# A change to a kernel

A Trainium2 kernel in raw Bass. Each change is traced through the code before it is run; then its result is given, and at the end why.

## The inputs

From the reference program:

~~~python
D_MODEL = 1024
BATCH = 1
SEQ = 256
DEPTH = 4
CTX_LEN = 256
GRID_W = 64
N_MIXERS = 3
WIDTH = D_MODEL
POOL_WINDOWS = (2, 4, 8, 16)
N_POOL_GROUPS = 4
POOL_GROUP = WIDTH // N_POOL_GROUPS
HEAD_DIM = 64
N_HEADS = WIDTH // HEAD_DIM
WIN_ROWS_MAX = 8
WIN_COLS = 16
CONV_WIDTH = 3
EPS = 1e-6
N_POOL_LAYERS = (DEPTH + 2) // 3
N_NA_LAYERS = (DEPTH + 1) // 3
N_CONV_LAYERS = DEPTH // 3
DEPTH_2 = 2
CHUNK = 64
D_HEAD = 64
QBLOCK = 128
ROPE_THETA = 10000.0
A_HEADS = 4
A_DV = 2 * D_HEAD
B_HEADS = 8
B_LOOKBACK = 8
B_BAND = (B_LOOKBACK + 1) * CHUNK
B_MAX_REL = 256
B_REL_SIZE = CHUNK + B_MAX_REL
C_HEADS = 4
C_DV = 2 * D_HEAD
N_BRANCH = 3
D_FF = 2816
A_QK = A_HEADS * 2 * D_HEAD
A_V = A_HEADS * A_DV
B_QKV = B_HEADS * D_HEAD
C_QK = C_HEADS * D_HEAD
C_V = C_HEADS * C_DV
SPLITS = (A_QK, A_QK, A_V, B_QKV, B_QKV, B_QKV, C_QK, C_QK, C_V, C_V, N_BRANCH * D_MODEL)
IN_COLS = sum(SPLITS)
_drawn_inputs = setup_inputs
def setup_inputs(seed=0):
    out = dict(first_inputs(seed))
    for name, value in second_inputs(seed + 1).items():
        if name != "x":
            out[name + "_2"] = value
    return out
def setup_inputs(seed=0):
    import zlib
    import numpy as np
    out = dict(_drawn_inputs(seed))
    spreads = {}
    factors = {'norm_g': 2.746,
     'na_rpb': 8.0,
     'conv_db': 8.0,
     'ffn1_norm_2': 3.905,
     'a_q_norm_2': 7.157,
     'a_k_norm_2': 6.998,
     'a_lambda_k1_2': 3.426,
     'a_subln_2': 13.165,
     'b_q_norm_2': 8.0,
     'b_k_norm_2': 8.0,
     'c_out_norm_2': 6.845,
     'ffn2_norm_2': 3.981,
     'b_rel_bias_2': 3.465}
    for name, (base, spread) in spreads.items():
        noise = np.random.default_rng([zlib.crc32(name.encode()), seed]).standard_normal(out[name].shape)
        drawn = base * np.exp(spread * noise) if base else spread * noise
        out[name] = __import__('jax').numpy.asarray(drawn.astype(out[name].dtype))
    for name, factor in factors.items():
        out[name] = (out[name] * factor).astype(out[name].dtype)
    return out
~~~

## The kernel

This version passes the check below. Parts that the changes do not touch are left out, as marked.

~~~python
from contextlib import ExitStack
import concourse.bass as bass
from concourse import mybir
F32 = mybir.dt.float32
F32R = mybir.dt.float32r
ALU = mybir.AluOpType
ACT = mybir.ActivationFunctionType
AX = mybir.AxisListType
P = 128
D = 1024
SEQ = 256
NT = SEQ // P
KC = D // P
EPS = 1e-6
DEPTH = 4
HD = 64
GRID_W = 64
NA_HEADS = 16
RPB_C = 31
RPB_HEAD = 15 * RPB_C
LAYERS = 2
FF = 2816
FFB = 352
IN_COLS = 7680
REL_HEAD = 320
REL_ROW = 8 * REL_HEAD
MASKED = -1.0e30
LAM_INIT = (0.8 - 0.6, 0.8 - 0.6 * 0.7408182206817179)
RAW_SLOTS = 8
SPLIT_SLOTS = 4
SLOT = 1024
ADA_GROUPS = DEPTH * 6 * 4
C_COND, C_FFN1, C_MIX, C_FFN2, C_PSCALE, C_DW, C_DB, C_ADAB, C_NORMG = 0, 16, 32, 48, 64, 80, 104, 112, 208
NCOL = 240
AQ, AK, AV, BQ, BK, BV, CQ, CK, CV, CG, GATES = 0, 512, 1024, 1536, 2048, 2560, 3072, 3328, 3584, 4096, 4608
NA_COLS, NA_CTX, CTX_RES = 4096, 8192, 12288
POOL_COLS = 2048
ZT, ZT_ROW, CONV_Y = 8192, SEQ + 2, 8192 + 8 * (SEQ + 2)
NA_ROW = 7680
REL_PITCH = 3072
PLAN = [("ada", ADA_GROUPS, 24), ("p0_in", 16, 4), ("p0_grp", 2, 2), ("p0_out", 8, 2), ("na_in", 32, 8), ("na_out", 8, 2),
        ("cv_in", 32, 8), ("cv_out", 8, 2), ("p3_in", 16, 4), ("p3_grp", 2, 2), ("p3_out", 8, 2)]
for _l in range(LAYERS):
    PLAN += [(f"f1_in{_l}", 64, 16), (f"f1_down{_l}", 22, 2), (f"mix_in{_l}", 60, 15), (f"br0{_l}", 4, 2), (f"br1{_l}", 4, 2),
             (f"br2{_l}", 4, 2), (f"mix_out{_l}", 8, 2), (f"f2_in{_l}", 64, 16), (f"f2_down{_l}", 22, 2)]
G0, B0, GN = {}, {}, {}
# ... lines 47 to 50 left out
GROUPS = _g
def group_size(g):
    return 2 * FFB if any(G0[s] <= g < G0[s] + GN[s] for s in G0 if s[:4] in ("f1_i", "f2_i")) else SLOT
SIZES = [group_size(g) for g in range(GROUPS)]
class Signal:
    def __init__(self, sem, name, marks):
        self.sem, self.name, self.n, self.marks = sem, name, 0, marks
    def one(self, what):
        self.n += 1
        self.marks[self.name, what] = self.n
        return 1
    def count(self, what):
        return self.marks.get((self.name, what), 1)
def on(base, step, i):
    return base if i is None else i * step + base
def free(ap, dims, at=0):
    return bass.AP(ap.tensor, ap.offset + at, [list(ap.ap[0])] + [list(d) for d in dims])
def program(nc, I, out, marks):
    na_rows = nc.dram_tensor("na_rows", (GRID_W, NA_ROW), F32, kind="Internal").ap()
    rel_rows = nc.dram_tensor("rel_rows", (LAYERS, P, REL_PITCH), F32, kind="Internal").ap()
    with ExitStack() as ctx:
        def sb(name, shape, dt=F32):
            return ctx.enter_context(nc.sbuf_tensor(name, shape, dt))
        def sem(name):
            return ctx.enter_context(nc.semaphore(name))
        raw = sb("raw", [P, RAW_SLOTS, SLOT])
# ... lines 77 to 80 left out
        full = sb("full", [P, 2048])
        x_res = sb("x_res", [P, NT, D])
        proj = sb("proj", [P, NT * IN_COLS])
        bias = sb("bias", [P, 3072])
        qt = sb("qt", [P, 24, SEQ])
        pt = sb("pt", [P, 2048])
# ... lines 87 to 89 left out
        cols = sb("cols", [P, NCOL])
        mods = sb("mods", [P, DEPTH * 24, 2])
        gains = sb("gains", [P, DEPTH, 2, KC])
        cond = sb("cond", [P, 2, KC])
# ... lines 94 to 96 left out
        stat = sb("stat", [P, 64])
        rstat = sb("rstat", [P, 64])
        eps = sb("eps", [P, 1])
        where = nc.lookup_mloc(qt).addr
        xt_hi.append(nc.alloc_sbuf_tensor_at("xt_hi_ctx", [P, KC, SEQ], F32R, offset=where))
        xt_lo.append(nc.alloc_sbuf_tensor_at("xt_lo_ctx", [P, KC, SEQ], F32R, offset=where + KC * SEQ * 4))
        ps = ctx.enter_context(nc.psum_tensor("ps", [P, 8, 512], F32))
        raw_in = [sem(f"raw_in{s}") for s in range(RAW_SLOTS)]
        hi_done = sem("hi_done")
        lo_done = sem("lo_done")
        group_used = sem("group_used")
        acc_free = [sem("acc_free0"), sem("acc_free1")]
# ... lines 109 to 114 left out
        pe_done, act_done, dve_done = sem("pe_done"), sem("act_done"), sem("dve_done")
        pe_s, act_s, dve_s = (Signal(x, n, marks) for x, n in ((pe_done, "pe"), (act_done, "act"), (dve_done, "dve")))
        def reads(b, i=None):
            return on(b // 2 + 2, 1, i)
        def end_of(stage):
            return G0[stage] + GN[stage] - 1
        def pj(col, n, width, t=None, at=0, p0=0, p1=P):
            base = proj[p0:p1, 0:1]
            if t is None:
                return free(base, [[width, NT], [1, n]], at + col)
            return free(base, [[1, n]], at + t * width + col)
        block = ctx.enter_context(nc.Block())
        @block.sync
        def _(sp):
            sent = [0]
            def send(src, dst_shape, i=None):
                g = sent[0]
                slot, prev = g % RAW_SLOTS, g - RAW_SLOTS
                if prev >= 0:
                    if prev < ADA_GROUPS:
                        sp.wait_ge(group_used, on(prev + 1, 8, i))
                    else:
                        sp.wait_ge(lo_done, on(prev - ADA_GROUPS + 1, 8, i))
                dst = free(raw[:, slot, 0:1], dst_shape)
                sp.dma_start(dst, src).then_inc(raw_in[slot], 16)
                sent[0] += 1
            def narrow(w, blocks, nw):
                v = w.rearrange("(c p) n -> p c n", p=P)
                def groups(n0, n, i=None):
                    for j in range(n * 4):
                        b = on(n0 + j // 4, 2, i)
                        c = (j % 4) * 2
                        send(v[:, c:c + 2, bass.ds(b * nw, nw)], [[nw, 2], [1, nw]], i)
                first = 2 if sent[0] in (0, ADA_GROUPS) else 0
                if first:
                    groups(0, first)
                k = (blocks - first) // 2
                if k > 1:
                    with sp.Fori(0, k) as i:
                        groups(first, 2, i)
                    sent[0] += 8 * (k - 1)
                elif k:
                    groups(first, 2)
                if (blocks - first) % 2:
                    groups(blocks - 1, 1)
            def wide(w, chunks):
                k = chunks // 8
                if k > 1:
                    with sp.Fori(0, k) as i:
                        for j in range(8):
                            send(w[bass.ds(i * 1024 + j * P, P), :], [[1, D]], i)
                    sent[0] += 8 * (k - 1)
                elif k:
                    for j in range(8):
                        send(w[j * P:(j + 1) * P, :], [[1, D]])
                for j in range(8 * k, chunks):
                    send(w[j * P:(j + 1) * P, :], [[1, D]])
            def pool_weights(j):
                narrow(I["pool_w_in"][j], 4, 512)
                grp = I["pool_w_grp"][j].rearrange("g (c p) n -> p g c n", p=P)
                for h in range(2):
                    send(grp[:, 2 * h:2 * h + 2], [[512, 2], [256, 2], [1, 256]])
                wide(I["pool_w_out"][j], 8)
            for l in range(DEPTH):
                narrow(I["ada_w"][l], 6, 512)
            pool_weights(0)
            narrow(I["na_w_in"][0], 8, 512)
            wide(I["na_w_out"][0], 8)
            narrow(I["conv_w_in"][0], 8, 512)
            wide(I["conv_w_out"][0], 8)
# ... lines 185 to 205 left out
        @block.gpsimd
        def _(pool):
            def low(g, size, i=None):
                pool.wait_ge(hi_done, on(g - ADA_GROUPS + 1, 8, i))
                s = g % SPLIT_SLOTS
                pool.tensor_tensor(w_lo[:, s, 0:size], raw[:, g % RAW_SLOTS, 0:size], w_hi[:, s, 0:size].bitcast(F32),
                                   ALU.subtract).then_inc(lo_done, 1)
            g = ADA_GROUPS
            while g < GROUPS:
                size, n = SIZES[g], 1
                while g + n < GROUPS and SIZES[g + n] == size:
                    n += 1
                if n >= 16:
                    with pool.Fori(0, n // 8) as i:
                        for j in range(8):
                            low(g + j, size, i)
                    g, n = g + n // 8 * 8, n % 8
                for j in range(n):
                    low(g + j, size)
                g += n
        @block.scalar
        def _(act):
            parts = [0]
            def split(n, i=None):
                for _ in range(n):
                    s = parts[0]
                    g = s + ADA_GROUPS
                    if g >= GROUPS:
                        return
                    act.wait_ge(raw_in[g % RAW_SLOTS], on(16 * (g // RAW_SLOTS + 1), 16, i))
                    if s >= SPLIT_SLOTS:
                        act.wait_ge(group_used, on(g - SPLIT_SLOTS + 1, 8, i))
                    act.activation(w_hi[:, s % SPLIT_SLOTS, 0:SIZES[g]], raw[:, g % RAW_SLOTS, 0:SIZES[g]],
                                   ACT.Copy).then_inc(hi_done, 1)
                    parts[0] += 1
# ... lines 241 to 260 left out
                     bass.AP(I["rel"].tensor, l * REL_ROW, [[0, P], [1, REL_PITCH - REL_ROW]]), scratch_in)
            act.wait_ge(dve_done, dve_s.count("cols"))
            act.activation(cond[:], free(cols[:, 0:1], [[8, 2], [1, 8]], C_COND), ACT.Silu).then_inc(act_done, act_s.one("cond"))
            def rms(key, srcs):
                for s, src in enumerate(srcs):
                    for t in range(NT):
                        if s:
                            act.wait_ge(act_done, act_s.count(("ss", key, s - 1, t)))
                        act.activation(full[:, t * D:(t + 1) * D], src(t), ACT.Square,
                                                  accum_out=stat[:, 2 * s + t:2 * s + t + 1]).then_inc(act_done, act_s.one(("ss", key, s, t)))
                act.wait_ge(act_done, act_s.count(("ss", key, len(srcs) - 1, NT - 1)))
                n = 2 * len(srcs)
                act.activation(rstat[:, 0:n], stat[:, 0:n], ACT.Sqrt, bias=eps[:], scale=1.0 / D).then_inc(act_done, act_s.one(("rms", key)))
            def ctx_res(t):
                return free(proj[:, 0:1], [[1, D]], CTX_RES + t * D)
            def high_of_full(key, s, n=4, last=None):
                for k in range(n):
                    act.wait_ge(dve_done, dve_s.count(("full", key, s, k)))
                    if last is not None:
                        act.wait_ge(group_used, last + 1)
                    act.activation(xt_hi[s][:, 2 * k:2 * k + 2, :], free(full[:, 0:1], [[256, 2], [1, 256]], k * 512),
                                              ACT.Copy).then_inc(act_done, act_s.one(("xhi", key, s, k)))
# ... lines 283 to 289 left out
            def pool_layer(name, streams):
                g, b = G0[name + "_in"], B0[name + "_in"]
                for n in range(4):
                    split(4)
                    if n >= 2:
                        act.wait_ge(group_used, g + 4 * n + 3 + 1)
                        for s in range(streams):
                            bk = 4 * s + 2 * ((b + n) % 2)
                            ins = act.activation(pj(D + (n - 2) * 512, 512, POOL_COLS, at=s * 2 * POOL_COLS),
                                                 ps[:, bk:bk + 2, :], ACT.Silu)
                        ins.then_inc(acc_free[(b + n) % 2], 1)
                for s in range(streams):
                    high_of_psum(name + "d", s, 4, last=end_of(name + "_in"))
                split(2)
                for s in range(streams):
                    high_of_full(name + "z", s, last=end_of(name + "_grp"))
                split(8)
# ... lines 307 to 447 left out
                split(4)
                high_of_full(f"m{l}", 0, last=end_of(f"br2{l}"))
                split(8)
            rms("p0", [lambda t: x_res[:, t, :], ctx_res])
            split(4)
            for s in range(2):
                high_of_full("p0", s)
# ... lines 455 to 501 left out
        def _(pe):
            held = {}
            def read_out(bank):
                if bank in held:
                    reader, what = held.pop(bank)
                    pe.wait_ge(reader.sem, reader.count(what))
# ... lines 508 to 512 left out
            def bank_of(b, t):
                return 2 * (b % 2) + t % 2 + 4 * (t // 2)
            def weights(g, i=None):
                pe.wait_ge(lo_done, on(g - ADA_GROUPS + 1, 8, i))
                return g % SPLIT_SLOTS
            def one_block(b, g, nw, tiles, key=None, i=None):
                pe.wait_ge(acc_free[(b - 2) % 2], reads(b - 2, i))
                for k in range(4):
                    s = weights(g + k, i)
                    if key:
                        for st in range(len(tiles) // 2):
                            pe.wait_ge(dve_done, dve_s.count(("xt", key, st, k)))
                    for t in tiles:
                        for c in range(2):
                            last = mm3(ps[:, bank_of(b, t), 0:nw], t, 2 * k + c, w_hi[:, s, c * nw:(c + 1) * nw],
                                       w_lo[:, s, c * nw:(c + 1) * nw], k == 0 and c == 0, k == 3 and c == 1)
                    last.then_inc(group_used, 1)
            def blocks(stage, n, nw, key, tiles=(0, 1)):
                g, b = G0[stage], B0[stage]
                for j in range(2):
                    one_block(b + j, g + 4 * j, nw, tiles, key if j == 0 else None)
                if n >= 6:
                    with pe.Fori(0, n // 2 - 1) as i:
                        for j in range(2):
                            one_block(b + 2 + j, g + 8 + 4 * j, nw, tiles, i=i)
                else:
                    for j in range(2, n // 2 * 2):
                        one_block(b + j, g + 4 * j, nw, tiles)
                if n % 2:
                    one_block(b + n - 1, g + 4 * (n - 1), nw, tiles)
            def wide(stage, key, chunks, tiles=(0, 1), slot0=0):
                g, b = G0[stage], B0[stage]
                pe.wait_ge(acc_free[(b - 2) % 2], reads(b - 2))
                pe.wait_ge(acc_free[(b - 1) % 2], reads(b - 1))
                for k in range(chunks):
                    s = weights(g + k)
                    if k % 2 == 0:
                        for st in range(len(tiles) // 2):
                            pe.wait_ge(dve_done, dve_s.count(("xt", key, st, k // 2)))
                    for t in tiles:
                        for nb in range(2):
                            last = mm3(ps[:, bank_of(b + nb, t), :], t, slot0 + k, w_hi[:, s, nb * 512:(nb + 1) * 512],
                                       w_lo[:, s, nb * 512:(nb + 1) * 512], k == 0, k == chunks - 1)
                    last.then_inc(group_used, 1)
# ... lines 557 to 580 left out
            def pool_layer(name, l, streams):
                tiles = range(2 * streams)
                blocks(name + "_in", 4, 512, name, tiles)
                pe.wait_ge(acc_free[(B0[name + "_in"] + 2) % 2], reads(B0[name + "_in"] + 2))
                pe.wait_ge(acc_free[(B0[name + "_in"] + 3) % 2], reads(B0[name + "_in"] + 3))
                if l:
                    pe.wait_ge(table_in, 16)
                for s in range(streams):
                    for k in range(4):
                        bank = 4 + k
                        read_out(bank)
                        for c in range(2):
                            for t in range(NT):
                                last = pe.matmul(ps[:, bank, c * SEQ:(c + 1) * SEQ],
                                                 pj((2 * k + c) * P, P, POOL_COLS, t=t, at=s * 2 * POOL_COLS),
                                                 free(bias[:, 0:1], [[1, SEQ]], k * 512 + t * SEQ), start=t == 0, stop=t == 1)
                        last.then_inc(pe_done, pe_s.one(("tp", name + "d", s, k)))
                        held[bank] = (dve_s, ("xt", name + "d", s, k))
                if streams > 1:
                    for bank in range(4, 8):
                        read_out(bank)
                g, b = G0[name + "_grp"], B0[name + "_grp"]
                for h in range(2):
                    s = weights(g + h)
                    for st in range(streams):
                        pe.wait_ge(dve_done, dve_s.count(("xt", name + "d", st, 2 * h + 1)))
                    for t in tiles:
                        for pg in range(2):
                            for c in range(2):
                                w = slice(pg * 512 + c * 256, pg * 512 + c * 256 + 256)
                                last = mm3(ps[:, bank_of(b + h, t), pg * 256:pg * 256 + 256], t, 2 * (2 * h + pg) + c,
                                           w_hi[:, s, w], w_lo[:, s, w], c == 0, c == 1)
                    last.then_inc(group_used, 1)
                pe.wait_ge(acc_free[(b) % 2], reads(b))
                pe.wait_ge(acc_free[(b + 1) % 2], reads(b + 1))
                gates(name, streams, l)
                for s in range(streams):
                    for k in range(4):
                        turn(name + "z", s, k, lambda t, c: pj((2 * k + c) * P, P, POOL_COLS, t=t, at=s * 2 * POOL_COLS),
                             (dve_s, ("full", name + "z", s, k)))
                if streams > 1:
                    for bank in range(4, 8):
                        read_out(bank)
                wide(name + "_out", name + "z", 8, tiles)
                if streams > 1:
                    pe.wait_ge(acc_free[(B0[name + "_out"]) % 2], reads(B0[name + "_out"]))
                    pe.wait_ge(acc_free[(B0[name + "_out"] + 1) % 2], reads(B0[name + "_out"] + 1))
            def na_layer():
                g, b = G0["na_in"], B0["na_in"]
                for bank in range(4, 8):
                    read_out(bank)
                for j in range(8):
                    one_block(b + j, g + 4 * j, 512, (0, 1, 2, 3) if 2 <= j < 6 else (0, 1), "na" if j == 0 else None)
                    if j == 1:
                        for k in range(4):
                            pe.wait_ge(dve_done, dve_s.count(("xt", "na", 1, k)))
                pe.wait_ge(acc_free[(b + 6) % 2], reads(b + 6))
                pe.wait_ge(acc_free[(b + 7) % 2], reads(b + 7))
                for k in range(12):
                    if k < 8:
                        src = (lambda t, c: pj((2 * k + c) * P, P, NA_COLS, t=t))
                    else:
# ... lines 643 to 810 left out
            pe.transpose(ps[:, 4, 112:240], proj[:, P:2 * P], ident[:]).then_inc(pe_done, pe_s.one("cols"))
            held[4] = (dve_s, "cols")
            pe.wait_ge(act_done, act_s.count("cond"))
            def ada_block(b, i=None):
                pe.wait_ge(acc_free[(b - 2) % 2], reads(b - 2, i))
                for k in range(4):
                    g = 4 * b + k
                    pe.wait_ge(raw_in[g % RAW_SLOTS], on(16 * (g // RAW_SLOTS + 1), 16, i))
                    for c in range(2):
                        for q in range(4):
                            last = pe.matmul(ps[:, 2 * (b % 2), 2 * q:2 * q + 2],
                                             raw[:, g % RAW_SLOTS, c * 512 + q * P:c * 512 + (q + 1) * P], cond[:, :, 2 * k + c],
                                             start=k + c + q == 0, stop=k + c == 4, skip_group_check=True)
                    last.then_inc(group_used, 1)
            with pe.Fori(0, DEPTH * 3) as i:
                for j in range(2):
                    ada_block(j, i)
            pe.wait_ge(dve_done, dve_s.count(("gains", DEPTH - 1, 1)))
            for s in range(2):
                turn_normed("p0", s)
            for bank in range(4, 8):
# ... lines 832 to 847 left out
        @block.vector
        def _(dve):
            dve.memset(eps[:], EPS).then_inc(acc_free[0], 1)
            dve.memset(stat[:], 0.0).then_inc(acc_free[1], 1)
            dve.wait_ge(small_in, 16 * SMALL)
            dve.wait_ge(pe_done, pe_s.count("cols"))
            dve.tensor_copy(cols[:], ps[:, 4, 0:NCOL]).then_inc(dve_done, dve_s.one("cols"))
            dve.wait_ge(dve_done, dve_s.count("cols"))
            with dve.Fori(0, DEPTH * 3) as i:
                for b in range(2):
                    dve.wait_ge(group_used, on(4 * b + 3 + 1, 8, i))
                    for c in range(2):
                        last = dve.tensor_tensor(mods[:, bass.ds(i * 8 + 4 * b, 4), c], free(ps[:, 2 * b, 0:1], [[2, 4]], c),
                                                 cols[:, bass.ds(i * 8 + 4 * b + C_ADAB, 4)], ALU.add)
                    last.then_inc(acc_free[b], 1)
            dve.wait_ge(acc_free[(22) % 2], reads(22))
            dve.wait_ge(acc_free[(23) % 2], reads(23))
            for l in range(DEPTH):
                for c in range(2):
                    dve.scalar_tensor_tensor(
                        out=gains[:, l, c, :], in0=mods[:, 24 * l + 8:24 * l + 16, c], scalar=1.0,
                        in1=cols[:, C_NORMG + 8 * l:C_NORMG + 8 * l + 8], op0=ALU.add, op1=ALU.mult).then_inc(dve_done, dve_s.one(("gains", l, c)))
            dve.wait_ge(dve_done, dve_s.count(("gains", DEPTH - 1, 1)))
            def normed(key, srcs):
                n = 2 * len(srcs)
                dve.wait_ge(act_done, act_s.count(("rms", key)))
                dve.reciprocal(rstat[:, 0:n], rstat[:, 0:n]).then_inc(dve_done, dve_s.one(("rinv", key)))
                dve.wait_ge(dve_done, dve_s.count(("rinv", key)))
                for s, src in enumerate(srcs):
                    for t in range(NT):
                        dve.tensor_scalar(pj(s * 2048, D, D, t=t), src(t), rstat[:, 2 * s + t:2 * s + t + 1], None,
                                                     ALU.mult).then_inc(dve_done, dve_s.one(("xn", key, s, t)))
# ... lines 880 to 883 left out
            def fulls(key, s, make):
                for k in range(4):
                    dve.wait_ge(pe_done, pe_s.count(("tp", key, s, k)))
                    make(key, s, k)
                    if k:
                        low_of_full(key, s, k - 1)
                low_of_full(key, s, 3)
# ... lines 891 to 898 left out
            def modulated(l):
                return scaled(lambda s, f: gains[:, l, s, f:f + 1], lambda s, f: mods[:, 24 * l + f, s:s + 1])
# ... lines 901 to 903 left out
                dve.tensor_copy(free(full[:, 0:1], [[1, 512]], k * 512), ps[:, 4 + k, :]).then_inc(dve_done, dve_s.one(("full", key, s, k)))
# ... lines 905 to 909 left out
            def pair_of(b, s=0):
                k = 4 * s + 2 * (b % 2)
                return ps[:, k:k + 2, :]
# ... lines 913 to 936 left out
                        dve.tensor_tensor(r, r, free(full[:, 0:1], [[512, 2], [1, 512]], s * 1024), ALU.add).then_inc(dve_done, dve_s.one(("x", stage, s, nb)))
            def pool_layer(name, l, j, streams):
                g, b = G0[name + "_in"], B0[name + "_in"]
                for n in range(2):
                    dve.wait_ge(group_used, g + 4 * n + 3 + 1)
                    for s in range(streams):
                        last = dve.tensor_copy(pj(n * 512, 512, POOL_COLS, at=s * 2 * POOL_COLS), pair_of(b + n, s))
                    last.then_inc(acc_free[(b + n) % 2], 1)
                for s in range(streams):
                    low_of_psum(name + "d", s, 4)
                g2, b2 = G0[name + "_grp"], B0[name + "_grp"]
                for h in range(2):
                    dve.wait_ge(group_used, g2 + h + 1)
                    dve.wait_ge(acc_free[(b + 2 + h) % 2], reads(b + 2 + h))
                    for s in range(streams):
                        at = s * 2 * POOL_COLS
                        last = dve.tensor_tensor(pj(h * 512, 512, POOL_COLS, at=at), pair_of(b2 + h, s),
                                                 pj(D + h * 512, 512, POOL_COLS, at=at), ALU.mult)
                    last.then_inc(acc_free[(b2 + h) % 2], 1)
                gate_rows(name, streams)
                for s in range(streams):
                    fulls(name + "z", s, column(C_PSCALE + 8 * j))
                gated_sum(name + "_out", name, streams)
            def na_layer():
                g, b = G0["na_in"], B0["na_in"]
                for n in range(6):
                    dve.wait_ge(group_used, g + 4 * n + 3 + 1)
                    last = dve.tensor_copy(pj(n * 512, 512, NA_COLS), pair_of(b + n))
                    if n >= 2:
                        last = dve.tensor_copy(pj((n - 2) * 512, 512, 2048, at=NA_CTX), pair_of(b + n, 1))
                    last.then_inc(acc_free[(b + n) % 2], 1)
                for k in range(0, 12, 2):
                    dve.wait_ge(pe_done, pe_s.count(("tp", "naq", 0, k)))
                    dve.tensor_scalar(qt[:, 2 * k:2 * k + 2, :], ps[:, 4 + k % 4, :].rearrange("p (c n) -> p c n", c=2),
# ... lines 971 to 1146 left out
                def weights(n):
                    dve.wait_ge(act_done, act_s.count(("ae", l, n, 1, 1)))
                    m = 8 + (n % 4) * 4
                    dve.reciprocal(rstat[:, m:m + 4], stat[:, m:m + 4]).then_inc(dve_done, dve_s.one(("ar", l, n)))
                    dve.wait_ge(dve_done, dve_s.count(("ar", l, n)))
                    dve.tensor_scalar(rstat[:, m + 2:m + 4], rstat[:, m + 2:m + 4], lam[:, 5:6], None, ALU.mult).then_inc(dve_done, dve_s.one(("alr", l, n)))
                    dve.wait_ge(dve_done, dve_s.count(("alr", l, n)))
                    o = (n % 2) * 1024
                    spans = ((0, P), (P, 3 * P))
                    for t, (a0, a1) in enumerate(spans):
                        e = full[:, o + 384 + a0:o + 384 + a1]
                        last = dve.tensor_scalar(e, e, rstat[:, m + 2 + t:m + 3 + t], None, ALU.mult)
                    last.then_inc(dve_done, dve_s.one(("aw1", l, n)))
                    dve.wait_ge(dve_done, dve_s.count(("aw1", l, n)))
                    for t, (a0, a1) in enumerate(spans):
                        e = full[:, o + a0:o + a1]
                        last = dve.scalar_tensor_tensor(out=e, in0=e, scalar=rstat[:, m + t:m + t + 1],
                                                        in1=full[:, o + 384 + a0:o + 384 + a1], op0=ALU.mult, op1=ALU.add)
                    last.then_inc(dve_done, dve_s.one(("aw", l, n)))
# ... lines 1166 to 1272 left out
            normed("p0", [x_tile, ctx_tile])
            for s in range(2):
                fulls("p0", s, modulated(0))
            pool_layer("p0", 0, 0, 2)
            normed("na", [x_tile, ctx_tile])
            for s in range(2):
                fulls("na", s, modulated(1))
            na_layer()
            normed("cv", [x_tile])
            fulls("cv", 0, modulated(2))
            conv_layer()
            normed("p3", [x_tile])
# ... lines 1285 to 1304 left out
SMALL = 17
USED = ("x", "c", "ctx", "c_ctx", "norm_g", "ada_w", "ada_b", "pool_w_in", "pool_w_grp", "pool_scale", "pool_w_out", "na_w_in",
# ... lines 1307 to 1318 left out
    first = np.clip(c[:P, None] - 8, 0, GRID_W - 16)
# ... lines 1320 to 1332 left out
def kernel(**inputs):
# ... lines 1334 to 1340 left out
    for _ in range(2):
        nc = bacc.Bacc("TRN2", target_bir_lowering=False, num_devices=1)
        aps = {n: nc.dram_tensor(f"in_{n}", a.shape, mybir.dt.from_np(a.dtype), kind="ExternalInput").ap() for n, a in arrays.items()}
        out = nc.dram_tensor("out_0", (1, SEQ, D), F32, kind="ExternalOutput").ap()
# ... lines 1345 to 1348 left out
~~~

## The check

Each version is built for the chip and then run in the instruction-level simulator with its race detector on. The run must end, and the outputs must be finite and agree with the reference within bounds. A version can fail by a data race, a semaphore race, a deadlock, NaN or inf, wrong values, a read of memory that it has not written, or a refusal by the build. The simulator fills memory that was never written with NaN and refuses most reads of bytes that still belong to an earlier tile. The race detector takes semaphore waits and drains, with what follows from them, as order. Queue order serves between TensorE's matmuls and transposes, except in the row-tile case below; on another engine it does not order a compute instruction's write after an earlier compute instruction's read, whatever the distance. It also counts as data races, when nothing orders them, two engines on one PSUM bank and 32-partition quadrant, reads included; two matmuls from different row tiles of one tiling mode into one bank and quadrant; and two Pool instructions in which different Q7 cores both read or both write the same 16 partitions, the cores being counted from each operand's start partition. A wait on an engine's compute instruction covers its earlier compute instructions. Most reads of SBUF or PSUM bytes last written under another tensor's name are refused, padding included.

## Change 1, to the kernel above

~~~diff
--- before.py
+++ after.py
@@ -29,7 +29,10 @@
 RAW_SLOTS = 8
 SPLIT_SLOTS = 4
 SLOT = 1024
-ADA_GROUPS = DEPTH * 6 * 4
+ADA_COLS = 6
+ADA_FIRST = 4
+ADA_BESIDE = {"p0_in": ((4, 5), (6, 7), (8,), (9,)),
+              "na_in": ((10,), (11,), (12, 13), (14, 15), (16, 17), (18, 19), (20, 21), (22, 23))}
 C_COND, C_FFN1, C_MIX, C_FFN2, C_PSCALE, C_DW, C_DB, C_ADAB, C_NORMG = 0, 16, 32, 48, 64, 80, 104, 112, 208
 NCOL = 240
 AQ, AK, AV, BQ, BK, BV, CQ, CK, CV, CG, GATES = 0, 512, 1024, 1536, 2048, 2560, 3072, 3328, 3584, 4096, 4608
@@ -38,7 +41,7 @@
 ZT, ZT_ROW, CONV_Y = 8192, SEQ + 2, 8192 + 8 * (SEQ + 2)
 NA_ROW = 7680
 REL_PITCH = 3072
-PLAN = [("ada", ADA_GROUPS, 24), ("p0_in", 16, 4), ("p0_grp", 2, 2), ("p0_out", 8, 2), ("na_in", 32, 8), ("na_out", 8, 2),
+PLAN = [("p0_in", 16, 4), ("p0_grp", 2, 2), ("p0_out", 8, 2), ("na_in", 32, 8), ("na_out", 8, 2),
         ("cv_in", 32, 8), ("cv_out", 8, 2), ("p3_in", 16, 4), ("p3_grp", 2, 2), ("p3_out", 8, 2)]
 for _l in range(LAYERS):
     PLAN += [(f"f1_in{_l}", 64, 16), (f"f1_down{_l}", 22, 2), (f"mix_in{_l}", 60, 15), (f"br0{_l}", 4, 2), (f"br1{_l}", 4, 2),
@@ -52,6 +55,11 @@
 def group_size(g):
     return 2 * FFB if any(G0[s] <= g < G0[s] + GN[s] for s in G0 if s[:4] in ("f1_i", "f2_i")) else SLOT
 SIZES = [group_size(g) for g in range(GROUPS)]
+def conditions(a):
+    return 2 if a < ADA_COLS + 4 else 1
+def ada_products(a, k=3):
+    before = sum(2 * conditions(x) * (3 if x < ADA_FIRST else 4) for x in range(a))
+    return before + 2 * conditions(a) * (k if a < ADA_FIRST else k + 1)
 class Signal:
     def __init__(self, sem, name, marks):
         self.sem, self.name, self.n, self.marks = sem, name, 0, marks
@@ -97,11 +105,14 @@
         stat = sb("stat", [P, 64])
         rstat = sb("rstat", [P, 64])
         eps = sb("eps", [P, 1])
+        ones = sb("ones", [P, 1])
         where = nc.lookup_mloc(qt).addr
         xt_hi.append(nc.alloc_sbuf_tensor_at("xt_hi_ctx", [P, KC, SEQ], F32R, offset=where))
         xt_lo.append(nc.alloc_sbuf_tensor_at("xt_lo_ctx", [P, KC, SEQ], F32R, offset=where + KC * SEQ * 4))
         ps = ctx.enter_context(nc.psum_tensor("ps", [P, 8, 512], F32))
         raw_in = [sem(f"raw_in{s}") for s in range(RAW_SLOTS)]
+        ada_in = [sem(f"ada_in{k}") for k in range(4)]
+        ada_product, ada_load_used, ada_summed, ada_read = (sem(x) for x in ("ada_product", "ada_load_used", "ada_summed", "ada_read"))
         hi_done = sem("hi_done")
         lo_done = sem("lo_done")
         group_used = sem("group_used")
@@ -116,6 +127,10 @@
         pe_s, act_s, dve_s = (Signal(x, n, marks) for x, n in ((pe_done, "pe"), (act_done, "act"), (dve_done, "dve")))
         def reads(b, i=None):
             return on(b // 2 + 2, 1, i)
+        def ada_slot(k):
+            return (pt[:, 0:1024], pt[:, 1024:2048], bias[:, 2048:3072], free(proj[:, 0:1], [[1, 1024]], 14336))[k]
+        def ada_sum(a, s):
+            return full[:, (a % 2) * 1024 + s * 512:(a % 2) * 1024 + s * 512 + 512]
         def end_of(stage):
             return G0[stage] + GN[stage] - 1
         def pj(col, n, width, t=None, at=0, p0=0, p1=P):
@@ -131,23 +146,36 @@
                 g = sent[0]
                 slot, prev = g % RAW_SLOTS, g - RAW_SLOTS
                 if prev >= 0:
-                    if prev < ADA_GROUPS:
-                        sp.wait_ge(group_used, on(prev + 1, 8, i))
-                    else:
-                        sp.wait_ge(lo_done, on(prev - ADA_GROUPS + 1, 8, i))
+                    sp.wait_ge(lo_done, on(prev + 1, 8, i))
                 dst = free(raw[:, slot, 0:1], dst_shape)
                 sp.dma_start(dst, src).then_inc(raw_in[slot], 16)
                 sent[0] += 1
-            def narrow(w, blocks, nw):
+            def ada_weights(a):
+                v = I["ada_w"][a // ADA_COLS].rearrange("(c p) n -> p c n", p=P)
+                for k in range(4):
+                    if a:
+                        if k == 0 and a - 1 < ADA_FIRST:
+                            sp.wait_ge(ada_load_used, a)
+                        else:
+                            sp.wait_ge(ada_product, ada_products(a - 1, k))
+                    n0 = (a % ADA_COLS) * 512
+                    sp.dma_start(free(ada_slot(k), [[512, 2], [1, 512]]), v[:, 2 * k:2 * k + 2, n0:n0 + 512]).then_inc(ada_in[k], 16)
+            def narrow(w, blocks, nw, beside=None):
                 v = w.rearrange("(c p) n -> p c n", p=P)
                 def groups(n0, n, i=None):
                     for j in range(n * 4):
                         b = on(n0 + j // 4, 2, i)
                         c = (j % 4) * 2
                         send(v[:, c:c + 2, bass.ds(b * nw, nw)], [[nw, 2], [1, nw]], i)
-                first = 2 if sent[0] in (0, ADA_GROUPS) else 0
-                if first:
-                    groups(0, first)
+                if beside:
+                    for n in range(blocks):
+                        groups(n, 1)
+                        if n == 1 and beside[0][0] >= ADA_COLS:
+                            sp.wait_ge(dve_done, dve_s.count(("x", "p0_out", 1, 1)))
+                        for a in (beside[n - 1] if n else ()) + (beside[n] if n == blocks - 1 else ()):
+                            ada_weights(a)
+                    return
+                first = 0
                 k = (blocks - first) // 2
                 if k > 1:
                     with sp.Fori(0, k) as i:
@@ -169,16 +197,16 @@
                         send(w[j * P:(j + 1) * P, :], [[1, D]])
                 for j in range(8 * k, chunks):
                     send(w[j * P:(j + 1) * P, :], [[1, D]])
-            def pool_weights(j):
-                narrow(I["pool_w_in"][j], 4, 512)
+            def pool_weights(j, beside=None):
+                narrow(I["pool_w_in"][j], 4, 512, beside)
                 grp = I["pool_w_grp"][j].rearrange("g (c p) n -> p g c n", p=P)
                 for h in range(2):
                     send(grp[:, 2 * h:2 * h + 2], [[512, 2], [256, 2], [1, 256]])
                 wide(I["pool_w_out"][j], 8)
-            for l in range(DEPTH):
-                narrow(I["ada_w"][l], 6, 512)
-            pool_weights(0)
-            narrow(I["na_w_in"][0], 8, 512)
+            for a in range(ADA_FIRST):
+                ada_weights(a)
+            pool_weights(0, ADA_BESIDE["p0_in"])
+            narrow(I["na_w_in"][0], 8, 512, ADA_BESIDE["na_in"])
             wide(I["na_w_out"][0], 8)
             narrow(I["conv_w_in"][0], 8, 512)
             wide(I["conv_w_out"][0], 8)
@@ -206,11 +234,11 @@
         @block.gpsimd
         def _(pool):
             def low(g, size, i=None):
-                pool.wait_ge(hi_done, on(g - ADA_GROUPS + 1, 8, i))
+                pool.wait_ge(hi_done, on(g + 1, 8, i))
                 s = g % SPLIT_SLOTS
                 pool.tensor_tensor(w_lo[:, s, 0:size], raw[:, g % RAW_SLOTS, 0:size], w_hi[:, s, 0:size].bitcast(F32),
                                    ALU.subtract).then_inc(lo_done, 1)
-            g = ADA_GROUPS
+            g = 0
             while g < GROUPS:
                 size, n = SIZES[g], 1
                 while g + n < GROUPS and SIZES[g + n] == size:
@@ -229,7 +257,7 @@
             def split(n, i=None):
                 for _ in range(n):
                     s = parts[0]
-                    g = s + ADA_GROUPS
+                    g = s
                     if g >= GROUPS:
                         return
                     act.wait_ge(raw_in[g % RAW_SLOTS], on(16 * (g // RAW_SLOTS + 1), 16, i))
@@ -261,12 +289,12 @@
                      bass.AP(I["rel"].tensor, l * REL_ROW, [[0, P], [1, REL_PITCH - REL_ROW]]), scratch_in)
             act.wait_ge(dve_done, dve_s.count("cols"))
             act.activation(cond[:], free(cols[:, 0:1], [[8, 2], [1, 8]], C_COND), ACT.Silu).then_inc(act_done, act_s.one("cond"))
-            def rms(key, srcs):
+            def rms(key, srcs, squares=full[:]):
                 for s, src in enumerate(srcs):
                     for t in range(NT):
                         if s:
                             act.wait_ge(act_done, act_s.count(("ss", key, s - 1, t)))
-                        act.activation(full[:, t * D:(t + 1) * D], src(t), ACT.Square,
+                        act.activation(free(squares[:, 0:1], [[1, D]], t * D), src(t), ACT.Square,
                                                   accum_out=stat[:, 2 * s + t:2 * s + t + 1]).then_inc(act_done, act_s.one(("ss", key, s, t)))
                 act.wait_ge(act_done, act_s.count(("ss", key, len(srcs) - 1, NT - 1)))
                 n = 2 * len(srcs)
@@ -448,7 +476,7 @@
                 split(4)
                 high_of_full(f"m{l}", 0, last=end_of(f"br2{l}"))
                 split(8)
-            rms("p0", [lambda t: x_res[:, t, :], ctx_res])
+            rms("p0", [lambda t: x_res[:, t, :], ctx_res], free(proj[:, 0:1], [[1, 2048]], 8192))
             split(4)
             for s in range(2):
                 high_of_full("p0", s)
@@ -513,31 +541,43 @@
             def bank_of(b, t):
                 return 2 * (b % 2) + t % 2 + 4 * (t // 2)
             def weights(g, i=None):
-                pe.wait_ge(lo_done, on(g - ADA_GROUPS + 1, 8, i))
+                pe.wait_ge(lo_done, on(g + 1, 8, i))
                 return g % SPLIT_SLOTS
-            def one_block(b, g, nw, tiles, key=None, i=None):
+            def ada_sums(beside, bank):
+                for j, a in enumerate(beside):
+                    pe.wait_ge(ada_product, ada_products(a))
+                    for s in range(conditions(a)):
+                        for q in range(4):
+                            last = pe.matmul(ps[:, bank, 8 * j + 2 * q + s:8 * j + 2 * q + s + 1],
+                                             ada_sum(a, s)[:, q * P:(q + 1) * P], ones[:], start=True, stop=True)
+                    last.then_inc(ada_summed, 1)
+            def one_block(b, g, nw, tiles, key=None, i=None, beside=()):
                 pe.wait_ge(acc_free[(b - 2) % 2], reads(b - 2, i))
+                ada_sums(beside, bank_of(b, 3))
                 for k in range(4):
                     s = weights(g + k, i)
                     if key:
                         for st in range(len(tiles) // 2):
                             pe.wait_ge(dve_done, dve_s.count(("xt", key, st, k)))
                     for t in tiles:
+                        if beside and k == 0 and t == 3:
+                            pe.wait_ge(ada_read, beside[-1] + 1)
                         for c in range(2):
                             last = mm3(ps[:, bank_of(b, t), 0:nw], t, 2 * k + c, w_hi[:, s, c * nw:(c + 1) * nw],
                                        w_lo[:, s, c * nw:(c + 1) * nw], k == 0 and c == 0, k == 3 and c == 1)
                     last.then_inc(group_used, 1)
             def blocks(stage, n, nw, key, tiles=(0, 1)):
                 g, b = G0[stage], B0[stage]
+                beside = ADA_BESIDE.get(stage, ((),) * n)
                 for j in range(2):
-                    one_block(b + j, g + 4 * j, nw, tiles, key if j == 0 else None)
+                    one_block(b + j, g + 4 * j, nw, tiles, key if j == 0 else None, beside=beside[0] if j else ())
                 if n >= 6:
                     with pe.Fori(0, n // 2 - 1) as i:
                         for j in range(2):
                             one_block(b + 2 + j, g + 8 + 4 * j, nw, tiles, i=i)
                 else:
                     for j in range(2, n // 2 * 2):
-                        one_block(b + j, g + 4 * j, nw, tiles)
+                        one_block(b + j, g + 4 * j, nw, tiles, beside=beside[j - 1])
                 if n % 2:
                     one_block(b + n - 1, g + 4 * (n - 1), nw, tiles)
             def wide(stage, key, chunks, tiles=(0, 1), slot0=0):
@@ -585,6 +625,9 @@
                 pe.wait_ge(acc_free[(B0[name + "_in"] + 3) % 2], reads(B0[name + "_in"] + 3))
                 if l:
                     pe.wait_ge(table_in, 16)
+                else:
+                    ada_sums(ADA_BESIDE["p0_in"][-1], 7)
+                    pe.wait_ge(ada_read, ADA_BESIDE["p0_in"][-1][-1] + 1)
                 for s in range(streams):
                     for k in range(4):
                         bank = 4 + k
@@ -630,12 +673,15 @@
                 for bank in range(4, 8):
                     read_out(bank)
                 for j in range(8):
-                    one_block(b + j, g + 4 * j, 512, (0, 1, 2, 3) if 2 <= j < 6 else (0, 1), "na" if j == 0 else None)
+                    one_block(b + j, g + 4 * j, 512, (0, 1, 2, 3) if 2 <= j < 6 else (0, 1), "na" if j == 0 else None,
+                              beside=ADA_BESIDE["na_in"][j - 1] if j else ())
                     if j == 1:
                         for k in range(4):
                             pe.wait_ge(dve_done, dve_s.count(("xt", "na", 1, k)))
                 pe.wait_ge(acc_free[(b + 6) % 2], reads(b + 6))
                 pe.wait_ge(acc_free[(b + 7) % 2], reads(b + 7))
+                ada_sums(ADA_BESIDE["na_in"][-1], 7)
+                pe.wait_ge(ada_read, DEPTH * ADA_COLS)
                 for k in range(12):
                     if k < 8:
                         src = (lambda t, c: pj((2 * k + c) * P, P, NA_COLS, t=t))
@@ -811,21 +857,23 @@
             pe.transpose(ps[:, 4, 112:240], proj[:, P:2 * P], ident[:]).then_inc(pe_done, pe_s.one("cols"))
             held[4] = (dve_s, "cols")
             pe.wait_ge(act_done, act_s.count("cond"))
-            def ada_block(b, i=None):
-                pe.wait_ge(acc_free[(b - 2) % 2], reads(b - 2, i))
-                for k in range(4):
-                    g = 4 * b + k
-                    pe.wait_ge(raw_in[g % RAW_SLOTS], on(16 * (g // RAW_SLOTS + 1), 16, i))
-                    for c in range(2):
-                        for q in range(4):
-                            last = pe.matmul(ps[:, 2 * (b % 2), 2 * q:2 * q + 2],
-                                             raw[:, g % RAW_SLOTS, c * 512 + q * P:c * 512 + (q + 1) * P], cond[:, :, 2 * k + c],
-                                             start=k + c + q == 0, stop=k + c == 4, skip_group_check=True)
-                    last.then_inc(group_used, 1)
-            with pe.Fori(0, DEPTH * 3) as i:
-                for j in range(2):
-                    ada_block(j, i)
-            pe.wait_ge(dve_done, dve_s.count(("gains", DEPTH - 1, 1)))
+            for a in range(ADA_FIRST):
+                bank = 2 * (a % 2)
+                if a >= 2:
+                    pe.wait_ge(ada_read, a - 1)
+                pe.wait_ge(ada_in[0], 16 * (a + 1))
+                for c in range(2):
+                    for q in range(4):
+                        last = pe.matmul(ps[:, bank, 2 * q:2 * q + 2], ada_slot(0)[:, c * 512 + q * P:c * 512 + (q + 1) * P],
+                                         cond[:, :, c], start=c + q == 0, stop=False, skip_group_check=True)
+                last.then_inc(ada_load_used, 1)
+                pe.wait_ge(ada_product, ada_products(a))
+                for s in range(2):
+                    for q in range(4):
+                        last = pe.matmul(ps[:, bank, 2 * q + s:2 * q + s + 1], ada_sum(a, s)[:, q * P:(q + 1) * P], ones[:],
+                                         start=False, stop=s + q == 4, skip_group_check=True)
+                last.then_inc(ada_summed, 1)
+            pe.wait_ge(dve_done, dve_s.count(("gains", 0, 1)))
             for s in range(2):
                 turn_normed("p0", s)
             for bank in range(4, 8):
@@ -848,26 +896,58 @@
         @block.vector
         def _(dve):
             dve.memset(eps[:], EPS).then_inc(acc_free[0], 1)
+            dve.memset(ones[:], 1.0)
             dve.memset(stat[:], 0.0).then_inc(acc_free[1], 1)
             dve.wait_ge(small_in, 16 * SMALL)
             dve.wait_ge(pe_done, pe_s.count("cols"))
             dve.tensor_copy(cols[:], ps[:, 4, 0:NCOL]).then_inc(dve_done, dve_s.one("cols"))
             dve.wait_ge(dve_done, dve_s.count("cols"))
-            with dve.Fori(0, DEPTH * 3) as i:
-                for b in range(2):
-                    dve.wait_ge(group_used, on(4 * b + 3 + 1, 8, i))
+            dve.wait_ge(act_done, act_s.count("cond"))
+            def ada_block(a):
+                made = ada_products(a - 1) if a else 0
+                n = conditions(a)
+                if a >= 2:
+                    dve.wait_ge(ada_summed, a - 1)
+                first = 1 if a < ADA_FIRST else 0
+                for k in range(first, 4):
+                    dve.wait_ge(ada_in[k], 16 * (a + 1))
                     for c in range(2):
-                        last = dve.tensor_tensor(mods[:, bass.ds(i * 8 + 4 * b, 4), c], free(ps[:, 2 * b, 0:1], [[2, 4]], c),
-                                                 cols[:, bass.ds(i * 8 + 4 * b + C_ADAB, 4)], ALU.add)
-                    last.then_inc(acc_free[b], 1)
-            dve.wait_ge(acc_free[(22) % 2], reads(22))
-            dve.wait_ge(acc_free[(23) % 2], reads(23))
-            for l in range(DEPTH):
-                for c in range(2):
+                        w = ada_slot(k)[:, c * 512:(c + 1) * 512]
+                        for s in range(n):
+                            by = cond[:, s, 2 * k + c:2 * k + c + 1]
+                            if k == first and c == 0:
+                                dve.tensor_scalar(ada_sum(a, s), w, by, None, ALU.mult).then_inc(ada_product, 1)
+                            else:
+                                dve.wait_ge(ada_product, made + 1 - n)
+                                dve.scalar_tensor_tensor(out=ada_sum(a, s), in0=w, scalar=by, in1=ada_sum(a, s), op0=ALU.mult,
+                                                         op1=ALU.add).then_inc(ada_product, 1)
+                            made += 1
+                assert made == ada_products(a)
+            def ada_columns(a, bank, at=0):
+                dve.wait_ge(ada_summed, a + 1)
+                for s in range(conditions(a)):
+                    last = dve.tensor_tensor(mods[:, 4 * a:4 * a + 4, s], free(ps[:, bank, 0:1], [[2, 4]], at + s),
+                                             cols[:, C_ADAB + 4 * a:C_ADAB + 4 * a + 4], ALU.add)
+                last.then_inc(ada_read, 1)
+            def ada_beside(stage, n, count):
+                beside = ADA_BESIDE.get(stage, ((),) * count)[n]
+                for a in beside:
+                    ada_block(a)
+                for j, a in enumerate(beside):
+                    ada_columns(a, 7 if n == count - 1 else 2 * ((B0[stage] + n + 1) % 2) + 5, 8 * j)
+            def layer_gains(l):
+                dve.wait_ge(ada_read, ADA_COLS * l + 4)
+                for c in range(2 if l < 2 else 1):
                     dve.scalar_tensor_tensor(
                         out=gains[:, l, c, :], in0=mods[:, 24 * l + 8:24 * l + 16, c], scalar=1.0,
                         in1=cols[:, C_NORMG + 8 * l:C_NORMG + 8 * l + 8], op0=ALU.add, op1=ALU.mult).then_inc(dve_done, dve_s.one(("gains", l, c)))
-            dve.wait_ge(dve_done, dve_s.count(("gains", DEPTH - 1, 1)))
+                dve.wait_ge(dve_done, dve_s.count(("gains", l, 1 if l < 2 else 0)))
+            for a in range(ADA_FIRST):
+                ada_block(a)
+                if a:
+                    ada_columns(a - 1, 2 * ((a - 1) % 2))
+            ada_columns(ADA_FIRST - 1, 2 * ((ADA_FIRST - 1) % 2))
+            layer_gains(0)
             def normed(key, srcs):
                 n = 2 * len(srcs)
                 dve.wait_ge(act_done, act_s.count(("rms", key)))
@@ -937,11 +1017,13 @@
                         dve.tensor_tensor(r, r, free(full[:, 0:1], [[512, 2], [1, 512]], s * 1024), ALU.add).then_inc(dve_done, dve_s.one(("x", stage, s, nb)))
             def pool_layer(name, l, j, streams):
                 g, b = G0[name + "_in"], B0[name + "_in"]
-                for n in range(2):
-                    dve.wait_ge(group_used, g + 4 * n + 3 + 1)
-                    for s in range(streams):
-                        last = dve.tensor_copy(pj(n * 512, 512, POOL_COLS, at=s * 2 * POOL_COLS), pair_of(b + n, s))
-                    last.then_inc(acc_free[(b + n) % 2], 1)
+                for n in range(4):
+                    ada_beside(name + "_in", n, 4)
+                    if n < 2:
+                        dve.wait_ge(group_used, g + 4 * n + 3 + 1)
+                        for s in range(streams):
+                            last = dve.tensor_copy(pj(n * 512, 512, POOL_COLS, at=s * 2 * POOL_COLS), pair_of(b + n, s))
+                        last.then_inc(acc_free[(b + n) % 2], 1)
                 for s in range(streams):
                     low_of_psum(name + "d", s, 4)
                 g2, b2 = G0[name + "_grp"], B0[name + "_grp"]
@@ -959,12 +1041,14 @@
                 gated_sum(name + "_out", name, streams)
             def na_layer():
                 g, b = G0["na_in"], B0["na_in"]
-                for n in range(6):
-                    dve.wait_ge(group_used, g + 4 * n + 3 + 1)
-                    last = dve.tensor_copy(pj(n * 512, 512, NA_COLS), pair_of(b + n))
-                    if n >= 2:
-                        last = dve.tensor_copy(pj((n - 2) * 512, 512, 2048, at=NA_CTX), pair_of(b + n, 1))
-                    last.then_inc(acc_free[(b + n) % 2], 1)
+                for n in range(8):
+                    ada_beside("na_in", n, 8)
+                    if n < 6:
+                        dve.wait_ge(group_used, g + 4 * n + 3 + 1)
+                        last = dve.tensor_copy(pj(n * 512, 512, NA_COLS), pair_of(b + n))
+                        if n >= 2:
+                            last = dve.tensor_copy(pj((n - 2) * 512, 512, 2048, at=NA_CTX), pair_of(b + n, 1))
+                        last.then_inc(acc_free[(b + n) % 2], 1)
                 for k in range(0, 12, 2):
                     dve.wait_ge(pe_done, pe_s.count(("tp", "naq", 0, k)))
                     dve.tensor_scalar(qt[:, 2 * k:2 * k + 2, :], ps[:, 4 + k % 4, :].rearrange("p (c n) -> p c n", c=2),
@@ -1274,10 +1358,13 @@
             for s in range(2):
                 fulls("p0", s, modulated(0))
             pool_layer("p0", 0, 0, 2)
+            layer_gains(1)
             normed("na", [x_tile, ctx_tile])
             for s in range(2):
                 fulls("na", s, modulated(1))
             na_layer()
+            layer_gains(2)
+            layer_gains(3)
             normed("cv", [x_tile])
             fulls("cv", 0, modulated(2))
             conv_layer()
~~~

### Trace

1. Hunks in order.
- Constants: `ADA_GROUPS` goes; `ADA_COLS`, `ADA_FIRST` and `ADA_BESIDE` arrive. `PLAN` loses "ada".
- Helpers: `conditions` and `ada_products` count DVE products.
- Storage: `ones` [P,1]; semaphores `ada_in[4]`, `ada_product`, `ada_load_used`, `ada_summed`, `ada_read`. `ada_slot` lies over `pt`, `bias[2048:3072]` and `proj[14336:15360]`; `ada_sum` lies over `full`.
- SP: `send` waits on `lo_done` only; `ada_weights` loads blocks; `narrow` interleaves them.
- Pool and ACT: group numbers start at 0. The p0 squares go to `proj[8192:10240]`.
- PE: `ada_sums` writes bank 5 or 7; the first four ada blocks use banks 0 and 2.
- DVE: `ada_block`, `ada_columns`, `ada_beside`, `layer_gains`, and longer loops in the pool and NA layers.

2. Renumbering. With B0 of p0_in at 0, `reads(-2)` = -1 + 2 = 1 and `reads(-1)` = 1. The `eps` and `stat` memsets give exactly one each to `acc_free[0]` and `acc_free[1]`. Block 2 asks for `reads(0)` = 2, which the DVE copy of block 0 supplies. The removed 96 is a multiple of 8, so raw and split slots keep their places. Group 8 waits `lo_done >= 1`, for prev 0. The counts agree.

3. `ones`: its memset has no increment. PE first reads it after `ada_product >= ada_products(0)` = 2*2*3 = 12, incremented by later DVE instructions, and a wait on those covers the earlier memset. Closed.

4. Load slots. Block 1, k=0 waits `ada_load_used >= 1`, which PE gives after reading slot 0; DVE starts at `first = 1` and never reads slot 0 there. Block 1, k=1 waits `ada_products(0, 1)` = 4, both conditions and both c of slot 1. Block 5, k=0 waits `ada_products(4, 0)`: before = 48, plus 4, so 52. Each load follows the last reader. `proj[14336:15360]` starts where ctx_res ends (12288 + 2048) and ends at NT * 7680.

5. Products in place. For n = 2 the first two instructions are s=0 and s=1; the third waits `made + 1 - 2`, which is the first of them. For n = 1 the wait is `made`. Each accumulation therefore follows its own predecessor.

6. Does `ada_block(4)` overwrite `full` while `low_of_full` reads it on DVE? The body of `low_of_full` is left out. If its last call waits for xhi 3, that ACT instruction waited for full 3 of s=1, which follows the low reads of pieces 0 and 1, exactly columns 0:1024. Block 5 writes 1024:2048 after block 4's own `ada_product` waits, which cover the remaining reads. Nothing printed contradicts this order.

7. First four blocks. a=0 goes to bank 0, a=1 to bank 2, and a=2 waits `ada_read >= 1` before bank 0 again. DVE reads a=0 from bank 0 after `ada_summed >= 1`, while PE may be in bank 2. The single start at c+q = 0 clears the bank, columns 2..7 then overwrite, and the `ones` products accumulate. No two engines share a bank unordered here. `gains` (0, 1), awaited by PE before p0, covers the read of a=3.

8. Progress of p0_in. SP sends groups 0..7, then ada 4 and 5, then 8..11. PE block 1 needs `ada_products(5)`; DVE makes it before waiting on `ada_summed`. Block 2 needs `acc_free[0]` = 2, given in DVE's n=0 trip. Block 3 needs `acc_free[1]` = 2, given in n=1, and ada 8 in n=2. No cycle appears.

9. Bank agreement. DVE n=0 takes 2*((0+0+1)%2)+5 = 7; PE block 1 takes `bank_of(1, 3)` = 2+1+4 = 7. For n=1 both take 5. The trailing (9,) uses 7 on both sides. Columns 8*j + 2*q + s match `at + s` with step 2.

10. Two blocks share one bank, so the order between sum and read matters. PE in block 1, beside = (4, 5), bank 7:
 - waits `ada_products(4)`, does 8 matmuls into columns 0..7, `last.then_inc(ada_summed, 1)` making 5;
 - waits `ada_products(5)`, does 8 matmuls into columns 8..15 of bank 7, making 6.

 DVE: `ada_block(4)`, `ada_block(5)`, then `ada_columns(4, 7, 0)` with `dve.wait_ge(ada_summed, a + 1)` = 5, reading bank 7, then `ada_columns(5, 7, 8)` with wait 6.

11. Does anything put the read of block 4's columns before or after PE's sums of block 5? Its wait of 5 is met by block 4's sums alone. PE's only wait between the two sets is `ada_products(5)`, incremented by instructions ahead of `ada_columns(4)` on DVE, so it says nothing about that read. The `ada_read` wait stands later, at `if beside and k == 0 and t == 3`. The pair is unordered both ways.

12. Timing agrees. If PE is early, the last product of block 5 releases its matmuls just as DVE issues `ada_columns(4)`, with 5 already reached. If PE is late, `ada_summed` = 5 releases DVE while PE goes straight into block 5's sums. Disjoint columns do not help: the Trainium skill's PSUM page states that a TensorE write and a VectorE read in one bank and quadrant collide whatever the address. Both accesses span all 128 partitions.

13. Remaining places. (6, 7) repeats this in bank 5, and (12, 13) through (20, 21) in na_in; (22, 23) repeats it in bank 7. Single-block entries (8,), (9,), (10,), (11,) do not. Gate columns are guarded for PE by `ada_read` waits of 10 and 24. Layers 2 and 3 use condition 0 only, matching the one-stream calls. The bodies of `load_bias`, `gates` and `gated_sum` are left out, so their use of `bias` and `full` is not judged.

14. Weighing: no earlier fault follows from the printed lines. The first expected report is an unordered conflict in PSUM bank 7 between DVE's read in `ada_columns(4)` and PE's `ada_sums` matmuls for block 5. The missing order exists on every schedule.

Verdict before the run: it fails with a data race (chance of passing: 5 in 100).

### Result

The version failed with a data race.

~~~text
PsumBankConflict: PSUM bank conflict (core 0): DVE READ(ps) and the earlier PE WRITE(ps) both use PSUM bank 7, partitions 0-31, and nothing orders them: the earlier instruction is PE instruction #210 and engine DVE is only synchronized with PE instructions through #202.
Prior Instruction I-4769 :  PE Matmult out=[dt.float32@ps_set+3599:[[4096, 128], [1, 1]]] in=[dt.float32@ones_set:[[1, 128], [1, 1]], dt.float32@full_set+1920:[[2048, 128], [1, 128]]] start_tensor_calc=True stop_tensor_calc=True tile_size=(128, 128) tile_position=(0, 0)  update:S[ada_summed]++1
Current Instruction I-12362 : DVE TensorTensor wait:S[ada_summed]>=5 out=[dt.float32@mods_set+32:[[192, 128], [2, 4]]] in=[dt.float32@ps_set+3584:[[4096, 128], [2, 4]], dt.float32@cols_set+128:[[240, 128], [1, 4]]] op=AluOpType.add 
~~~

## Trying a fix

Steps 10 and 11 found this. PE #210 writes offset 3599, bank 7 column 15, for block 5; the DVE read at 3584, released by `ada_summed` >= 5, knows PE only through #202. One wait in `ada_beside` for the last block's sums mends every pair.

~~~diff
--- before.py
+++ after.py
@@ -934,4 +934,6 @@
                 for a in beside:
                     ada_block(a)
+                if beside:
+                    dve.wait_ge(ada_summed, beside[-1] + 1)
                 for j, a in enumerate(beside):
                     ada_columns(a, 7 if n == count - 1 else 2 * ((B0[stage] + n + 1) % 2) + 5, 8 * j)
~~~

For (4, 5) DVE now waits for 6 before its first read, so all sums in the bank are complete. PE needs only products for those sums, and DVE has issued them before the wait, so no cycle arises. In na_in, `ada_products(22)` follows the reads of blocks 20 and 21 in bank 7. No count changes. What remains is a second fault in left-out uses of `pt`, `bias` or `full`. Chance of passing: 82 in 100.

The patched version passed the check.

The pass confirms that no unordered pair the check reports remains; nothing was run on a chip. The patch cures the fault, giving up only the overlap of an earlier block's read with later sums in the same bank. "PE needs only products" is false: `acc_free` waits stand before those sums too, also with no cycle. The doubt about left-out uses of `pt`, `bias` and `full` was a guess. A bank of its own for each block of a pair, with the `ada_read` wait ahead of the first later matmul into either bank, would be another remedy; it was not run.

## Why change 1 failed

The check and the Trainium skill's PSUM page give the rule: a TensorE write and a VectorE read in one bank and quadrant can collide even at disjoint columns when nothing orders them. Before the change each ada block had bank 0 or 2 to itself; DVE waited for its fourth `group_used`, and PE for `acc_free` before reuse. On a chip an overlap in time raises an error, and the colliding read mostly returns wrong data.

The trace in hindsight. The verdict of the trace was right, with the cause reported. Steps 10 to 12 decided it.

Step 8 is false in "DVE makes it before waiting on `ada_summed`": `ada_block(5)` itself first waits `ada_summed` >= 4. That is met by the four opening blocks, so no cycle follows.

The other counts recompute: 12, 4, 52, `reads(0)` = 2, banks 7 and 5. Step 6 rested on the left-out `low_of_full`. The pass of the patched version shows that no other fault trips the check, and its one wait also removes the repeats named in step 13.

To carry over. When several results share one PSUM bank and quadrant and another engine reads them one by one, check that each read is ordered, one way or the other, against every write into that bank and quadrant, not only against the writes of the columns it reads.
